# A change to a kernel

A Trainium2 kernel in raw Bass. Each change is traced through the code before it is run; then its result is given, and at the end why.

## The inputs

From the reference program:

~~~python
D_MODEL = 1024
BATCH = 1
SEQ = 256
DEPTH = 2
DEC_BATCH = 8
DEC_SEQ = 8
PAST_LEN = 2048
PAGE_SIZE = 128
POOL_GROUPS = 4
POOL_GROUP_DIM = 128
POOL_WIDTH = POOL_GROUPS * POOL_GROUP_DIM
POOL_WINDOWS = (2, 4, 8, 16)
POOL_BUF = max(POOL_WINDOWS) - 1
POOL_OUT_GROUP = D_MODEL // POOL_GROUPS
CONV_WIDTH = 512
CONV_KERNEL = 31
CONV_BUF = CONV_KERNEL - 1
DN_HEADS = 4
DN_DK = 128
DN_DV = 128
DN_QK = DN_HEADS * DN_DK
DN_V = DN_HEADS * DN_DV
QKV_WIDTH = 2 * DN_QK + DN_V
SHORT_KERNEL = 4
SHORT_BUF = SHORT_KERNEL - 1
CHUNK = 64
N_BRANCH = 3
POOL_OFF = 0
CONV_A_OFF = POOL_OFF + POOL_WIDTH
CONV_B_OFF = CONV_A_OFF + CONV_WIDTH
QKV_OFF = CONV_B_OFF + CONV_WIDTH
Z_OFF = QKV_OFF + QKV_WIDTH
DNA_OFF = Z_OFF + DN_V
DNB_OFF = DNA_OFF + DN_HEADS
GATE_OFF = DNB_OFF + DN_HEADS
IN_COLS = GATE_OFF + N_BRANCH * D_MODEL
D_FF = 2816
N_EXPERTS = 8
TOP_K = 2
D_FF_EXPERT = 1408
N_DENSE = (DEPTH + 1) // 2
N_MOE = DEPTH // 2
DEEPNORM_ALPHA = (2 * DEPTH) ** 0.25
~~~

The reference program's inputs, by name, type and shape:

~~~text
x_prompt: float32 [1, 256, 1024]
x_sample: float32 [8, 8, 1024]
state_pool: float32 [2, 8, 15, 512]
state_conv: float32 [2, 8, 30, 512]
state_qkv_conv: float32 [2, 8, 3, 1536]
state_delta: float32 [2, 8, 4, 128, 128]
w_in: float32 [2, 1024, 6664]
w_pool: float32 [2, 4, 128, 256]
pool_scale: float32 [2, 1024]
w_dw: float32 [2, 31, 512]
b_dw: float32 [2, 512]
conv_ln_g: float32 [2, 512]
conv_ln_b: float32 [2, 512]
w_conv_out: float32 [2, 512, 1024]
w_short: float32 [2, 4, 1536]
a_log: float32 [2, 4]
dt_bias: float32 [2, 4]
dn_norm_g: float32 [2, 128]
w_dn_out: float32 [2, 512, 1024]
w_out: float32 [2, 1024, 1024]
ln1_g: float32 [2, 1024]
ln1_b: float32 [2, 1024]
ffn_wg: float32 [1, 1024, 2816]
ffn_wu: float32 [1, 1024, 2816]
ffn_wd: float32 [1, 2816, 1024]
w_router: float32 [1, 1024, 8]
b_router: float32 [1, 8]
moe_wg: float32 [1, 8, 1024, 1408]
moe_wu: float32 [1, 8, 1024, 1408]
moe_wd: float32 [1, 8, 1408, 1024]
ln2_g: float32 [2, 1024]
ln2_b: float32 [2, 1024]
~~~

## The kernel

This version passes the check below. Parts that the changes do not touch are left out, as marked.

~~~python
import numpy as np
DEPTH, D, SEQ, NSEQ, TS = 2, 1024, 256, 8, 8
T = SEQ + NSEQ * TS
KT = D // 128
H = 4
CK, SK_, PB = 31, 4, 15
CB, SB = CK - 1, SK_ - 1
FT = 11
NE = 8
CAP = 128
ALPHA = (2 * DEPTH) ** 0.25
CHUNK = 64
WINDOWS = (2, 4, 8, 16)
GATE_OFF = 3592
UNIT = 1024
# ... lines 16 to 27 left out
NOUT = 6 + 1 + H
# ... lines 29 to 33 left out
WIN = 72
SCAT = 3
PAR = {}
_at = 0
for _n, _w in (("w_dw", 4 * CK), ("b_dw", 4), ("cg", 4), ("cb", 4), ("w_short", 12 * SK_), ("pscale", 8),
               ("dn_g", 1), ("ln1_g", 8), ("ln1_b", 8), ("ln2_g", 8), ("ln2_b", 8), ("a_log", 4), ("dt", 4)):
    PAR[_n] = (_at, _w)
    _at += _w
# ... lines 42 to 48 stand in the diff
    CON[_n] = (_at, _w)
    _at += _w
NCON = _at
def build(nc, io):
    import concourse.bass as bass
    from concourse import mybir
    from contextlib import ExitStack
    f32, f32r = mybir.dt.float32, mybir.dt.float32r
    ALU, ACT, AX = mybir.AluOpType, mybir.ActivationFunctionType, mybir.AxisListType
    ctx = ExitStack()
    with ctx:
        base = (nc.sbuf_base + 31) // 32 * 32
        def size(shape):
            return (int(np.prod(shape[1:])) * 4 + 31) // 32 * 32
        def lay(at, *plan):
            out = []
            for name, shape, dt in plan:
                assert base + at + size(shape) <= nc.sbuf_usable_end, (name, base + at + size(shape))
                out.append(nc.alloc_sbuf_tensor_at(name, shape, dt, offset=base + at))
# ... lines 68 to 74 stand in the diff
            ("raw", [128, 3, 2, UNIT], f32),
            ("Wh", [128, 3, UNIT], f32r), ("Wl", [128, 3, UNIT], f32r),
            ("wsm", [128, 8 * KT + NE * KT + 64], f32),
            ("sq", [128, 2, T], f32), ("std", [128, T], f32), ("rstd", [128, T], f32),
            ("ab", [128, 3, 8], f32),
            ("sc", [128, 9, 3, 4], f32),
            ("gs", [128, 4, 8], f32),
# ... lines 82 to 88 stand in the diff
        wab = wsm[:, WAB:WRT].rearrange("p (k n) -> p k n", n=8)
        wrt = wsm[:, WRT:BRT].rearrange("p (k n) -> p k n", n=NE)
        brt = wsm[:, BRT:BRT + NE]
        assert WRT + NE * (KT - 1) + WIN <= 8 * KT + NE * KT + 64
        (G, EXT) = lay(TOP, ("G", [128, 24, T], f32))
        (cxp, cxs, pxp, pxs, E1) = lay(EXT, ("cxp", [128, H, CB + SEQ], f32), ("cxs", [128, H, NSEQ, CB + TS], f32),
                                       ("pxp", [128, H, PB + SEQ], f32), ("pxs", [128, H, NSEQ, PB + TS], f32))
        (Ss, E2) = lay(EXT, ("Ss", [128, H, NSEQ, 128], f32))
        (qxp, qxs, qh, qT, kT, vT, Z, S, oT, tp, ts, TEMP) = lay(
            max(E1, E2), ("qxp", [128, 2, SB + SEQ], f32), ("qxs", [128, 2, NSEQ, SB + TS], f32),
            ("qh", [128, 12, NSEQ, SB], f32),
            ("qT", [128, H, T], f32), ("kT", [128, H, T], f32), ("vT", [128, H, T], f32), ("Z", [128, H, T], f32),
            ("S", [128, H, 128], f32), ("oT", [128, H, T], f32),
            ("tp", [128, 12, SB], f32), ("ts", [128, 12, NSEQ, SB], f32))
        (NT, YY, vb, kb, eg, aT, decT, dif, cacc, XX, T1, NN, kd, yb, E3) = lay(
            TEMP, *[(n, [128, H, 128], f32) for n in ("NT", "YY", "vb", "kb", "eg", "aT", "decT")],
            ("dif", [128, H, T], f32),
# ... lines 106 to 112 stand in the diff
        (Mh, Ml, E5) = lay(TEMP, ("Mh", [128, KT, T], f32r), ("Ml", [128, KT, T], f32r))
        (fh, fl, fraw, HT) = lay(TOP, ("fh", [128, 3, FUNIT], f32r), ("fl", [128, 3, FUNIT], f32r),
                                 ("fraw", [128, 5, FUNIT], f32))
        (Hh, Hl, acc, gbc, sg, hf, E6) = lay(HT, ("Hh", [128, FT, T], f32r), ("Hl", [128, FT, T], f32r),
                                             ("acc", [128, KT, T], f32), ("gbc", [128, NE, T], f32),
                                             ("sg", [128, 2, T], f32), ("hf", [128, 2, T], f32))
        (gexp, _) = lay(HT, ("gexp", [128, NE, 128], f32))
        (mraw, mh, ml, sg1, ACC) = lay(TOP, ("mraw", [128, MRAW, FUNIT], f32), ("mh", [128, MS, FUNIT], f32r),
                                       ("ml", [128, MS, FUNIT], f32r), ("sg1", [128, FUNIT], f32))
        assert ACC == HT + 2 * size([128, FT, T])
        (yh0, yl0, yh1, rk, rc, _) = lay(ACC + size([128, KT, T]), ("yh0", [128, D], f32r), ("yl0", [128, D], f32r),
                                         ("yh1", [128, D], f32r), ("rk", [128, 5, 3, NE], f32), ("rc", [128, 2, 3, NE, NE], f32))
        (yl1, _) = lay(SQAT, ("yl1", [128, D], f32r))
        assert size([1, D]) <= size([1, NE * KT + 64]) + size([1, 2, T]) + size([1, T])
        yh, yl = (yh0, yh1), (yl0, yl1)
        (sqx, _) = lay(sum(size(s) for s in ([1, NCON], [1, DEPTH, NPAR], [1, KT, T])), ("sqx", [128, KT, T], f32))
        XS = sum(size(s) for s in ([1, NCON], [1, DEPTH, NPAR], [1, KT, T]))
        (xeh, xel, xth, xtl, hTh, hTl, PT, Pm, E7) = lay(
# ... lines 131 to 134 left out
        assert E7 <= XS + 2 * size([1, KT, T]) + 12 * UNIT * 4
        (xg, xs, _) = lay(XS + size([1, 2, KT, 2 * CAP]) + size([1, KT, 2 * CAP]), ("xg", [128, 3, D], f32), ("xs", [128, 3, D], f32))
        (xf, _) = lay(E7 - size([1, FT, CAP]) - size([1, 2, T]) - size([1, 2, 3, 2, CAP]), ("xf", [128, D], f32))
        x_tok = nc.dram_tensor("x_tok", (T + 1, D), f32).ap()
        PS = [ctx.enter_context(nc.psum_tensor(f"ps{i}", [128, 512], f32)) for i in range(8)]
        def sem(name):
            return ctx.enter_context(nc.semaphore(name))
        def C(name, rows=128):
            o, w = CON[name]
            return con[0:rows, o:o + w]
        def ones(rows=128, n=128):
            return C("ones", rows).broadcast_to([rows, n])
        def picked(i):
            o, _ = CON["pick"]
# ... lines 149 to 154 stand in the diff
        def over(ap, n):
            return ap.unsqueeze(1).broadcast_to([ap.shape[0], n, ap.shape[1]])
        def along(ap, n):
            return ap.unsqueeze(2).broadcast_to([ap.shape[0], ap.shape[1], n])
        xa_in, xb_in, par_in, con_in, qh_in = sem("xa_in"), sem("xb_in"), sem("par_in"), sem("con_in"), sem("qh_in")
        state_in, ss_in, out_done = sem("state_in"), sem("ss_in"), sem("out_done")
        raw_in = [sem(f"raw_in{i}") for i in range(3)]
        w_hi, w_lo, unit_done = sem("w_hi"), sem("w_lo"), sem("unit_done")
        first_in, first_hi, first_lo = sem("first_in"), sem("first_hi"), sem("first_lo")
        evict_act, evict_dve = sem("evict_act"), sem("evict_dve")
        hist_zero, vch, ach = sem("hist_zero"), sem("vch"), sem("ach")
# ... lines 166 to 171 stand in the diff
        ln_std, ln_norm, aff_done, caff_done = sem("ln_std"), sem("ln_norm"), sem("aff_done"), sem("caff_done")
        yp_seen = sem("yp_seen")
        csig, csilu = sem("csig"), sem("csilu")
        split_hi, split_lo = sem("split_hi"), sem("split_lo")
# ... lines 176 to 188 left out
        ab_made, ab_moved, rt_made, rt_moved = sem("ab_made"), sem("ab_moved"), sem("rt_made"), sem("rt_moved")
# ... lines 190 to 258 left out
        def shifts(l, w):
            return 16 * l + 8 * (w - 1)
# ... lines 261 to 354 left out
        def _(sp):
# ... lines 356 to 382 left out
            for l in range(DEPTH):
# ... lines 384 to 396 left out
                if l == 0:
                    load_block(l, 1)
                    for dst, src in ((con[:, :], io["con"]), (wrt[:, :, :], io["w_router"]), (brt[:, :], io["b_router"])):
                        sp.dma_start(dst, src).then_inc(con_in, 16)
                for dst, src in ((wab[:, :, :], io["w_ab"][l]), (cxs[:, :, :, :], io["st_conv"][l]),
                                 (pxs[:, :, :, :], io["st_pool"][l])):
                    sp.dma_start(dst, src).then_inc(state_in, 16)
# ... lines 404 to 439 left out
            for m in range(0, KT, 2):
                sp.wait_ge(aff_done, shifts(DEPTH, 1) - KT + m + 2)
# ... lines 442 to 444 left out
        def _(pool):
# ... lines 446 to 453 left out
            def tap(l, i, k):
# ... lines 455 to 459 left out
                pool.tensor_tensor(cacc[:, i, :], cacc[:, i, :], G[:, 20 + n % 4, :], ALU.add).then_inc(tap_added, 1)
            def token_rows():
# ... lines 462 to 464 left out
                for t in range(3):
                    r = rows(t)
                    pool.tensor_tensor(xs[0:r, t, :], xtl[0:r, t, :].bitcast(f32), xth[0:r, t, :].bitcast(f32),
                                       ALU.add).then_inc(tok_sum, 1)
# ... lines 469 to 474 left out
            def fetch(e):
# ... lines 476 to 478 left out
                pool.indirect_dma_start(xg[:, e % 2, :], None, x_tok[:, :],
                                        bass.IndirectOffsetOnAxis(ap=row[:, e:e + 1], axis=0)).then_inc(xg_in[e % 2], 16)
# ... lines 481 to 506 left out
        def _(act):
            steps = [0]
            def link(ins):
                steps[0] += 1
                ins.then_inc(ach, 1)
                act.wait_ge(ach, steps[0])
# ... lines 513 to 526 left out
            def unit(l, u):
# ... lines 528 to 532 left out
                if u < U_AB:
# ... lines 534 to 538 left out
                    if u == 5:
                        act.wait_ge(state_in, 48 * (l + 1))
                        act.wait_ge(par_in, 16)
                        act.wait_ge(con_in, 48)
                    act.activation(qxs[:, u % 2, :, 0:SB], qh[:, u, :, :], ACT.Copy)
                    act.activation(tp[:, u, :], bank[:, SEQ - SB:SEQ], ACT.Copy)
                    act.activation(ts[:, u, :, :], sa[:, :, TS - SB:TS], ACT.Copy).then_inc(tails_done, 1)
                    act.activation(qxp[:, u % 2, SB:], pr, ACT.Copy)
                    act.activation(qxs[:, u % 2, :, SB:], sa, ACT.Copy).then_inc(evict_act, 1)
# ... lines 548 to 581 left out
            def tap(l, i, k):
# ... lines 583 to 592 left out
                ins = act.activation(dst[:, SEQ:T].rearrange("p (b t) -> p b t", b=NSEQ), cxs[:, i, :, k:k + TS], f,
# ... lines 594 to 614 left out
            def ab_part(l, stage):
                if stage == 0:
                    act.wait_ge(ab_made, l + 1)
                    act.activation(std[0:WIN, :], PS[6][0:WIN, 0:T], ACT.Copy).then_inc(ab_moved, 1)
                    return
                act.wait_ge(ab_done, l + 1)
# ... lines 621 to 627 stand in the diff
                act.activation(tmp3[:, 2, 0, :], par[:, l, PAR["a_log"][0]:PAR["a_log"][0] + 4], ACT.Exp).then_inc(ab_act, 1)
                act.activation(sc[:, 1, :, :], ab[:, :, 4:8], ACT.Tanh, scale=0.5).then_inc(ab_act, 1)
            def ln(l, w):
                k, n0 = 8, ln_at(l, w)
# ... lines 632 to 635 left out
                act.activation(warm[:, :], C("ones", 1), ACT.Sqrt)
# ... lines 637 to 642 left out
                if (l, w) == (DEPTH - 1, 2):
                    for m in range(k):
                        act.wait_ge(ln_norm, n0 + m + 1)
                        act.activation(X[:, m, :], X[:, m, :], ACT.Identity, bias=P(l, "ln2_b", m)).then_inc(aff_done, 1)
# ... lines 647 to 654 left out
                for m in range(k):
                    act.wait_ge(ln_norm, n0 + m + 1)
                    act.activation(Xh[:, m, :], X[:, m, :], ACT.Identity, bias=P(l, ("ln1_b", "ln2_b")[w - 1], m))\
# ... lines 658 to 673 left out
            def dsplit(l, i):
# ... lines 675 to 677 left out
                act.activation(dh[:, i, :] if i < 3 else Xh[:, 7, :], dif[:, i, :], ACT.Copy).then_inc(split_hi, 1)
            def csplit(l):
                for m in range(4):
                    act.wait_ge(csilu, l * 4 + m + 1)
                    act.activation(Xh[:, m, :], cacc[:, m, :], ACT.Copy, scale=0.5).then_inc(split_hi, 1)
            def delta(l, t, name):
# ... lines 684 to 698 left out
                elif name == "gc":
# ... lines 700 to 703 left out
                    act.activation(gs[:, :, :], b[:, 16:48].rearrange("p (h n) -> p h n", h=H), ACT.Exp).then_inc(inc, 1)
# ... lines 705 to 725 left out
                elif name == "v":
                    act.activation(vn[0:r, :, :], b[0:r, :].rearrange("p (h n) -> p h n", h=H), ACT.Copy).then_inc(inc, 1)
# ... lines 728 to 739 left out
            def rms(l, h):
                act.wait_ge(o_made, l * 4 + h + 1)
                act.activation(Xh[:, 4 + h, :], oT[:, h, :], ACT.Copy).then_inc(split_hi, 1)
# ... lines 743 to 779 left out
            def router(l):
                act.wait_ge(rt_made, 1)
                act.activation(std[0:WIN, :], PS[6][0:WIN, 0:T], ACT.Copy).then_inc(rt_moved, 1)
# ... lines 783 to 795 left out
            def experts():
# ... lines 797 to 821 left out
                for n in range(MT):
# ... lines 823 to 827 left out
                    if (i == 4 and e == 0) or (i == 7 and e % 2 == 0 and e < NE - 2):
                        p = 0 if i == 4 else e // 2 + 1
                        act.wait_ge(m_gs, p + 1)
                        act.activation(gslot[:, 2 * p:2 * p + 2], PS[3][:, 0:4:2], ACT.Copy).then_inc(m_gsc, 1)
# ... lines 832 to 851 left out
            for m in range(KT):
                if m % 4 == 0:
                    act.wait_ge(xa_in if m < 4 else xb_in, 16)
                act.activation(Xh[:, m, :], X[:, m, :], ACT.Copy).then_inc(split_hi, 1)
                if m % 4 == 3:
                    head(m // 4)
            for l in range(DEPTH):
# ... lines 859 to 887 left out
                else:
                    router(l)
                    experts()
                    with act.If(overflow(act)):
                        act.wait_ge(m_acc, 4 * NE)
                        for m in range(KT):
                            act.activation(Xh[:, m, :], X[:, m, :], ACT.Copy).then_inc(split_hi, 1)
# ... lines 895 to 898 left out
        def _(pe):
# ... lines 900 to 903 left out
            def part(l, u, p):
# ... lines 905 to 922 left out
                elif u == U_YP:
                    for m in (2 * p, 2 * p + 1):
# ... lines 925 to 927 left out
                        xh, xl = (dh[:, p, :], dl[:, p, :]) if p < 3 else (Xh[:, 7, :], Xl[:, 7, :])
# ... lines 929 to 933 left out
                else:
# ... lines 935 to 938 left out
                    for k in (2 * (p % 2), 2 * (p % 2) + 1):
# ... lines 940 to 942 left out
                        ins = mm3(gbank(l, g + m)[:, 0:T], hi[:, c], lo[:, c], Xh[:, k0 + k, :], Xl[:, k0 + k, :],
# ... lines 944 to 946 left out
            def ssq(l, i):
                if (l, i) == (0, 0):
                    pe.wait_ge(con_in, 48)
                pe.wait_ge(sqr_done, l * 8 + i + 1)
# ... lines 951 to 958 stand in the diff
            def by_token(bank, done):
                for t in range(3):
                    ins = pe.transpose(bank[0:rows(t), WIN * t:WIN * t + WIN], std[0:WIN, cols(t)], C("ident", WIN)[:, 0:WIN])
# ... lines 962 to 969 stand in the diff
            def ln(l, w):
                k, n0 = 8, ln_at(l, w)
                if w == 1:
                    pe.wait_ge(*read(l, 2, "s31"))
# ... lines 974 to 977 left out
                pe.matmul(PS[6][:, 0:T], ones(), rstd[:, :], start=True, stop=True).then_inc(ln_sum, 1)
                for m in range(k):
                    pe.wait_ge(ln_sq, n0 + m + 1)
                    pe.matmul(PS[7][:, 0:T], ones(), sqx[:, m, :], start=(m == 0), stop=(m == k - 1))\
                        .then_inc(ln_sqs, 1)
            def delta(l, t, name):
# ... lines 984 to 988 left out
                cum = C("cum_" + p)
                heads = range(H)
# ... lines 991 to 993 left out
                if name == "cm":
                    for m in range(4):
                        pe.wait_ge(*conved(l, m))
                        ins = pe.matmul(b[:, 0:T], ones(), cacc[:, m, :], start=(m == 0), stop=(m == 3))
                elif name == "cv":
                    for m in range(4):
                        pe.wait_ge(ln_sq, ln_at(l, 0) + m + 1)
                        ins = pe.matmul(b[:, 0:T], ones(), sq[:, m % 2, :], start=(m == 0), stop=(m == 3))
                        if m < 3:
                            ins.then_inc(ln_sqs, 1)
                elif name == "rs":
                    for h in heads:
                        pe.wait_ge(rms_sq, l * 4 + h + 1)
                        ins = pe.matmul(b[:, 0:T], picked(h), sq[:, h % 2, :], start=(h == 0), stop=(h == H - 1))
# ... lines 1008 to 1015 stand in the diff
                elif name == "gc":
                    pe.wait_ge(gb_made, l * 3 + t + 1)
                    for at, name_ in ((0, "cum_"), (4, "blk_")):
                        o = CON[name_ + p][0]
                        pe.matmul(b[:, at:at + 4], con[:, o:o + 128], sc[:, 0, t, :], start=True, stop=True)
                    for h in heads:
                        ins = pe.matmul(b[:, 16 + 8 * h:24 + 8 * h], gb[:, h, :], C("ind_" + p), start=True, stop=True)
# ... lines 1023 to 1025 left out
                elif name in ("kt", "vt"):
# ... lines 1027 to 1030 left out
                    for h in heads:
                        ins = pe.transpose(out4(h, r, 128), src[:, h, cs], C("ident"))
# ... lines 1033 to 1039 left out
                elif name == "NT":
                    pe.wait_ge(*read(l, t, "G"))
                    for h in heads:
                        ins = pe.transpose(b[0:r, 128 * h:128 * h + 128], NN[:, h, 0:r], C("ident"))
# ... lines 1044 to 1349 left out
        def _(dve):
# ... lines 1351 to 1355 left out
            def link(ins):
                dve.wait_ge(vch, step(ins))
            def seqs(ap):
                return ap.rearrange("p (b t) -> p b t", b=NSEQ)
            def qconv(l, i):
# ... lines 1361 to 1364 left out
                for k in range(SK_):
                    w = P(l, "w_short", SK_ * i + k)
                    for part in (0, 1):
                        src = qxp[:, s, k:k + SEQ] if part == 0 else qxs[:, s, :, k:k + TS]
                        out = dst[:, 0:SEQ] if part == 0 else seqs(dst[:, SEQ:T])
                        if k:
                            dve.wait_ge(vch, last[part])
                            ins = dve.scalar_tensor_tensor(out=out, in0=src, scalar=w, in1=out, op0=ALU.mult, op1=ALU.add)
# ... lines 1373 to 1379 left out
            def qact(l, i):
# ... lines 1381 to 1383 left out
                dve.scalar_tensor_tensor(out=dst, in0=yb[:, i % 2, :], scalar=1.0, in1=dst, op0=ALU.add, op1=ALU.mult)\
                    .then_inc(qs_done, 1)
            def glu(l, i):
                dve.wait_ge(*evicted(l, U_AB + 2 * i + 1))
                link(dve.scalar_tensor_tensor(out=cxp[:, i, CB:], in0=std[:, 0:SEQ], scalar=1.0, in1=cxp[:, i, CB:],
                                              op0=ALU.add, op1=ALU.mult))
                dve.scalar_tensor_tensor(out=cxs[:, i, :, CB:], in0=seqs(std[:, SEQ:T]), scalar=1.0,
                                         in1=cxs[:, i, :, CB:], op0=ALU.add, op1=ALU.mult).then_inc(glu_done, 1)
            def z_silu(l, i):
                dve.wait_ge(*evicted(l, U_Z + i))
                dve.scalar_tensor_tensor(out=Z[:, i, :], in0=sq[:, i % 2, :], scalar=1.0, in1=Z[:, i, :],
                                         op0=ALU.add, op1=ALU.mult).then_inc(z_done, 1)
# ... lines 1396 to 1413 stand in the diff
                d, levels = dif[:, i, :], WINDOWS[i].bit_length() - 1
                src = pxp[:, i, :] if part == 0 else pxs[:, i, :, :]
                def at(ap, a, b):
                    return ap[:, a:b] if part == 0 else ap[:, :, a:b]
                bufs = [pw[:, q, :] if part == 0 else pw[:, q, 0:NSEQ * n].rearrange("p (b t) -> p b t", b=NSEQ)
# ... lines 1419 to 1426 left out
                if s < levels:
                    lo, cur = 2 ** (s + 1) - 1, bufs[(s - 1) % 2] if s else src
                    ins = dve.tensor_tensor(at(bufs[s % 2], lo, n), at(cur, lo, n), at(cur, lo - 2 ** s, n - 2 ** s), ALU.add)
                elif s == levels:
                    out = d[:, 0:SEQ] if part == 0 else seqs(d[:, SEQ:T])
                    ins = dve.scalar_tensor_tensor(out=out, in0=at(whole_sum, PB, n), scalar=1.0 / w, in1=at(src, PB, n),
                                                   op0=ALU.mult, op1=ALU.subtract)
# ... lines 1434 to 1436 left out
                else:
                    ins = dve.tensor_tensor(d[:, 0:16], spare, src[:, PB:PB + 16], ALU.subtract)
# ... lines 1439 to 1442 left out
            def frest(e, i):
                w = UNIT if i < 2 * FT else FUNIT
                dve.wait_ge(f_hi, e * FU + (i + 1))
                dve.tensor_tensor(fl[:, i % 3, 0:w], fraw[:, i % 5, 0:w],
                                  fh[:, i % 3, 0:w].bitcast(f32), ALU.subtract).then_inc(f_lo, 1)
            def ln(l, w):
# ... lines 1449 to 1451 left out
                for m in range(k):
# ... lines 1453 to 1456 left out
                    dve.scalar_tensor_tensor(out=src[:, m, :], in0=PS[6][:, 0:T], scalar=-1.0 / (128 * k), in1=src[:, m, :],
                                             op0=ALU.mult, op1=ALU.add).then_inc(ln_cent, 1)
# ... lines 1459 to 1468 left out
                def shifted(m):
                    dve.wait_ge(ln_norm, n0 + m + 1)
                    dve.tensor_scalar(X[:, m, :], X[:, m, :], P(l, bias, m), None, ALU.add).then_inc(aff_done, 1)
                def rest(m):
                    dve.wait_ge(split_hi, split(l, "x1" if w == 1 else "x2", m))
                    dve.scalar_tensor_tensor(out=Xl[:, m, :], in0=X[:, m, :], scalar=P(l, bias, m),
                                             in1=Xh[:, m, :].bitcast(f32), op0=ALU.add, op1=ALU.subtract).then_inc(split_lo, 1)
# ... lines 1476 to 1498 left out
            def acc_start(l):
                dve.wait_ge(aff_done, shifts(l, 2))
                dve.tensor_scalar(acc[:, :, :], X[:, :, :], ALPHA, None, ALU.mult).then_inc(acc_init, 1)
            def cnorm(l, stage):
                n0 = ln_at(l, 0)
                if stage == 0:
                    dve.wait_ge(*read(l, 2, "cv"))
                    dve.wait_ge(ln_cent, n0 + 4)
                    link(dve.reciprocal(rstd[:, :], std[:, :]))
                    for m in range(4):
                        dve.tensor_tensor(cacc[:, m, :], cacc[:, m, :], rstd[:, :], ALU.mult).then_inc(ln_norm, 1)
                if stage == 3:
                    for m in range(4):
                        dve.wait_ge(csig, l * 4 + m + 1)
                        dve.scalar_tensor_tensor(out=cacc[:, m, :], in0=sq[:, m % 2, :], scalar=1.0, in1=cacc[:, m, :],
                                                 op0=ALU.add, op1=ALU.mult).then_inc(csilu, 1)
            def dsplit(l, i):
                dve.wait_ge(split_hi, split(l, "d", i))
                lo, hi = (dl[:, i, :], dh[:, i, :]) if i < 3 else (Xl[:, 7, :], Xh[:, 7, :])
                dve.tensor_tensor(lo, dif[:, i, :], hi.bitcast(f32), ALU.subtract).then_inc(split_lo, 1)
            def csplit(l):
                for m in range(4):
                    dve.wait_ge(split_hi, split(l, "c", m))
                    dve.scalar_tensor_tensor(out=Xl[:, m, :], in0=cacc[:, m, :], scalar=0.5,
# ... lines 1523 to 1529 stand in the diff
            def delta(l, t, name):
                j, r = number(l, t, name), rows(t)
                b = dbank(j)
                n4 = {"kt": 128, "vt": 128, "p0": 128, "p1": 128, "s0": 128, "s1": 128}.get(name, r)
                b4 = b[:, 0:4 * n4].rearrange("p (h n) -> p h n", h=H)
# ... lines 1535 to 1540 left out
                def lev(s, n="lev"):
                    o = CON[n][0] + 128 * s
                    return over(con[0:r, o:o + r], H)
# ... lines 1544 to 1549 left out
                elif name == "rs":
                    dve.wait_ge(*read(l, t, "rs"))
                    dve.reciprocal(rstd[:, :], std[:, :]).then_inc(rms_inv, 1)
# ... lines 1553 to 1557 left out
                elif name == "cm":
                    for m in range(4):
                        dve.wait_ge(*conved(l, m))
                        ins = dve.scalar_tensor_tensor(out=cacc[:, m, :], in0=b[:, 0:T], scalar=-1.0 / 512,
                                                       in1=cacc[:, m, :], op0=ALU.mult, op1=ALU.add)
# ... lines 1563 to 1567 left out
                elif name == "gc":
                    dve.wait_ge(*read(l, t, "gc"))
                    dve.tensor_tensor(scal(7), scal(4), scal(3), ALU.subtract).then_inc(dif_made, 1)
# ... lines 1571 to 1590 left out
                    dve.tensor_tensor(XX[0:r, :, 0:r], XX[0:r, :, 0:r], over(C("ident", r)[:, 0:r], H), ALU.add)\
# ... lines 1592 to 1603 left out
                    dve.tensor_tensor(YY[0:r, :, 0:r], YY[0:r, :, 0:r], over(C("ident", r)[:, 0:r], H), ALU.add)\
# ... lines 1605 to 1607 left out
                elif name[0] in "xy":
# ... lines 1609 to 1614 left out
                    dve.tensor_tensor(m[0:r, :, 0:r], m[0:r, :, 0:r], b4[0:r], ALU.add).then_inc(inc, 1)
                elif name in ("p0", "p1"):
                    q = slice(64 * int(name[1]), 64 * int(name[1]) + 64)
                    dve.wait_ge(*read(l, t, "u"))
                    dve.tensor_tensor(vn[q, :, :], uu[q, :, :], b4[q], ALU.subtract).then_inc(inc, 1)
# ... lines 1620 to 1628 left out
                elif name == "p":
                    dve.wait_ge(*read(l, t, "u"))
                    both = b[:, :].rearrange("p (h i a n) -> p h i a n", h=H, i=NSEQ, a=2)
                    at = [a.rearrange("p h (i n) -> p h i n", i=NSEQ) for a in (uu[:, :, 0:r], oT[:, :, cols(t)])]
                    dve.tensor_copy(at[1], both[:, :, :, 1, :])
                    dve.tensor_tensor(at[0], at[0], both[:, :, :, 0, :], ALU.subtract).then_inc(inc, 1)
                elif name == "o":
                    dve.wait_ge(*read(l, t, "p"))
                    dve.tensor_tensor(oT[:, :, cols(t)], oT[:, :, cols(t)], b4, ALU.add).then_inc(inc, 1)
# ... lines 1638 to 1657 left out
            def wrest(n):
                if n >= DEPTH * NU:
                    return
                if n == 0:
                    for c, made, done in ((slice(0, UNIT // 2), first_hi, first_lo), (slice(UNIT // 2, UNIT), w_hi, w_lo)):
                        dve.wait_ge(made, 1)
                        dve.tensor_tensor(Wl[:, 0, c], raw[:, 0, 0, c], Wh[:, 0, c].bitcast(f32), ALU.subtract).then_inc(done, 1)
# ... lines 1665 to 1668 left out
                dve.tensor_tensor(Wl[:, n % 3, :], raw[:, b % 3, u % 2, :],
                                  Wh[:, n % 3, :].bitcast(f32), ALU.subtract).then_inc(w_lo, 1)
            def part(l, u, p):
# ... lines 1672 to 1675 left out
                for m in (2 * p, 2 * p + 1):
                    dve.wait_ge(*evicted(l, FIRST[U_YP] + m))
                    dve.scalar_tensor_tensor(out=G[:, m, :], in0=G[:, m, :], scalar=1.0, in1=yb[:, m % 2, :],
                                             op0=ALU.add, op1=ALU.mult).then_inc(yp_done, 1)
            def branch(l, u, gate0, last_branch):
# ... lines 1681 to 1683 left out
                for i in range(2):
                    g = FIRST[u] + i
                    m = 2 * (u - (U_YD if last_branch else U_YC)) + i
                    dve.scalar_tensor_tensor(out=tt[:, i, :], in0=G[:, gate0 + m, :], scalar=1.0, in1=gbank(l, g)[:, 0:T],
                                             op0=ALU.add, op1=ALU.mult).then_inc(evict_dve, 1)
# ... lines 1689 to 1694 left out
            def mix(l, m):
                dve.wait_ge(split_hi, split(l, "m", m))
                dve.tensor_tensor(Ml[:, m, :], G[:, m, :], Mh[:, m, :].bitcast(f32), ALU.subtract).then_inc(split_lo, 1)
            def unit(l, u):
# ... lines 1699 to 1704 left out
                elif u >= U_WO:
                    m = u - U_WO
                    dve.wait_ge(unit_done, l * NU + u + 1)
                    dve.scalar_tensor_tensor(out=X[:, m, :], in0=X[:, m, :], scalar=2 * ALPHA, in1=gbank(l, FIRST[u])[:, 0:T],
                                             op0=ALU.mult, op1=ALU.add).then_inc(evict_dve, 1)
            def ffn(l):
                lo, hi = e_range(l)
                def rest(e, j):
                    dve.wait_ge(f_hhi, e * FT + (j + 1))
                    dve.tensor_tensor(Hl[:, j, :], hf[:, j % 2, :], Hh[:, j, :].bitcast(f32), ALU.subtract).then_inc(f_hlo, 1)
                def one(e, last):
# ... lines 1716 to 1735 left out
                    for m in range(8):
                        dve.wait_ge(f_done, e * FU + (3 + 2 * FT + m + 1))
                        dve.wait_ge(f_dev, e * 8 + (m + 1))
                        dve.tensor_tensor(acc[:, m, :], acc[:, m, :], PS[(2 * FT + m) % 6][:, 0:T], ALU.add).then_inc(f_dev, 1)
# ... lines 1740 to 1751 left out
            def router(l):
# ... lines 1753 to 1772 left out
                dve.tensor_tensor(ex, lg, mx.broadcast_to([128, 3, NE]), ALU.subtract).then_inc(rt_top, 1)
# ... lines 1774 to 1788 left out
            def mlo(n):
                w = mwidth(n % MN)
                dve.wait_ge(m_hi, n + 1)
                dve.tensor_tensor(ml[:, n % MS, 0:w], mraw[:, n % MRAW, 0:w],
                                  mh[:, n % MS, 0:w].bitcast(f32), ALU.subtract).then_inc(m_lo, 1)
            def experts(l):
                def x_rest(half):
                    for t in range(3):
                        q, s = 3 * half + t, slice(512 * half, 512 * half + 512)
                        dve.wait_ge(xt_act, q + 1)
                        dve.tensor_tensor(xtl[0:rows(t), t, s], PS[q][0:rows(t), :], xth[0:rows(t), t, s].bitcast(f32),
                                          ALU.subtract).then_inc(xt_dve, 1)
# ... lines 1801 to 1805 left out
                def turned(e, n):
                    dve.wait_ge(m_xea, 2 * e + n + 1)
                    own = slice(CAP * (e % 2), CAP * (e % 2) + CAP)
                    dve.tensor_tensor(xel[:, 4 * n:4 * n + 4, own], PS[n if e else 3 + n][:, :].rearrange("p (k n) -> p k n", k=4),
                                      xeh[:, 0, 4 * n:4 * n + 4, own].bitcast(f32), ALU.subtract).then_inc(m_xev, 1)
                def slot_rows(p):
                    dve.wait_ge(m_gsc, p + 1)
                    dve.tensor_copy(row[:, 2 * p:2 * p + 2], PS[3][:, 1:4:2]).then_inc(m_row, 1)
                def y_rest(e):
                    for c in range(2):
                        dve.wait_ge(m_yhi, 2 * e + c + 1)
                        s = slice(512 * c, 512 * c + 512)
                        dve.scalar_tensor_tensor(out=yl[e % 2][:, s], in0=PS[6 + c][:, :], scalar=gslot[:, e:e + 1],
                                                 in1=yh[e % 2][:, s].bitcast(f32), op0=ALU.mult, op1=ALU.subtract).then_inc(m_ylo, 1)
                def add(pair, m):
                    dve.wait_ge(m_sc, 8 * pair + m + 1)
                    dve.tensor_tensor(acc[:, m, :], acc[:, m, :], PS[6 + m % 2][:, 0:T], ALU.add).then_inc(m_acc, 1)
# ... lines 1823 to 1830 left out
                dve.tensor_scalar(flag[:, :], rk[:, 1, 0, 0:1], CAP + 0.5, None, ALU.is_gt).then_inc(flag_made, 1)
# ... lines 1832 to 1836 left out
                for n in range(MT):
# ... lines 1838 to 1855 left out
                    if i == MG + MU - 1:
# ... lines 1857 to 1865 left out
                        for c in range(3):
# ... lines 1867 to 1870 left out
                            dve.tensor_tensor(hTl[:, 4 * c:4 * c + k, :],
                                              PS[3 + c][:, 0:128 * k].rearrange("p (k n) -> p k n", k=k),
                                              hTh[:, 4 * c:4 * c + k, :].bitcast(f32), ALU.subtract).then_inc(m_tlo, 1)
# ... lines 1874 to 1877 left out
                for m in range(8):
                    add(NE // 2 - 1, m)
# ... lines 1880 to 1882 left out
            for m in range(KT):
                dve.wait_ge(split_hi, m + 1)
                dve.tensor_tensor(Xl[:, m, :], X[:, m, :], Xh[:, m, :].bitcast(f32), ALU.subtract).then_inc(split_lo, 1)
# ... lines 1886 to 1888 left out
            for l in range(DEPTH):
                for kind, x in steps_of(l):
                    if kind == "part":
                        part(l, *x)
                    elif kind == "unit":
                        unit(l, x)
                    elif kind == "qconv":
                        qconv(l, x)
                    elif kind == "qact":
# ... lines 1898 to 1903 stand in the diff
                    elif kind == "root":
                        root(l)
                    elif kind == "pool":
                        pool(l, *x)
# ... lines 1908 to 1932 left out
                else:
                    router(l)
                    experts(l)
                    with dve.If(overflow(dve)):
                        dve.wait_ge(asum, 2 * (KT - 1))
                        acc_start(l)
                        for m in range(KT):
                            dve.wait_ge(split_hi, split(l, "x1", m))
                            dve.tensor_tensor(Xl[:, m, :], X[:, m, :], Xh[:, m, :].bitcast(f32), ALU.subtract)\
# ... lines 1942 to 1946 left out
def _constants():
    i, j = np.arange(128)[:, None], np.arange(128)[None, :]
    out = np.zeros((128, NCON), np.float32)
    def put(name, a):
        o, w = CON[name]
# ... lines 1952 to 1958 stand in the diff
        put("cum_" + p, (same & (a <= b)).astype(np.float32))
        put("blk_" + p, same.astype(np.float32))
        put("strict_" + p, (same & (a > b)).astype(np.float32))
        put("ind_" + p, (a // c == np.arange(8)[None]).astype(np.float32))
    lev = [((i >> (s + 1)) == (j >> (s + 1))) & ((i >> s) & 1 == 1) & ((j >> s) & 1 == 0) for s in range(6)]
    put("lev", np.stack(lev, 1).astype(np.float32))
    put("lev0t", lev[0].T.astype(np.float32))
    put("invcnt", np.tile(np.concatenate([1.0 / np.minimum(np.arange(16) + 1, w) for w in WINDOWS]).astype(np.float32), (128, 1)))
    put("upto", (i <= j).astype(np.float32))
    put("tok", i + 128 * np.arange(3)[None, :] + 1)
    put("slot", np.tile(np.arange(1, 129, dtype=np.float32), (128, 1)))
    put("before", np.tile((np.arange(NE)[None, :] < np.arange(NE)[:, None]).astype(np.float32).ravel(), (128, 1)))
    return out
def _tiles(a):
    return np.moveaxis(a.reshape(a.shape[:-1] + (-1, 128)), -1, 0)
def kernel(**inputs):
# ... lines 1975 to 1977 left out
    a = {k: np.asarray(v) for k, v in inputs.items()}
# ... lines 1979 to 1982 left out
    x = np.concatenate([a["x_prompt"][0], a["x_sample"].reshape(-1, D)], 0)
    mix, wab = [], []
    for l in L:
        w = a["w_in"][l]
        pool, ca, cb, qkv, z = w[:, 0:512], w[:, 512:1024], w[:, 1024:1536], w[:, 1536:3072], w[:, 3072:3584]
        ab = np.stack([units(ca), units(cb)], 2).reshape(128, 8, UNIT)
        mix.append(np.concatenate([
            units(qkv), ab, units(pool), units(z), units(w[:, GATE_OFF:]),
# ... lines 1991 to 2047 left out
~~~

## The check

Each version is built for the chip and then run in the instruction-level simulator with its race detector on. The run must end, and the outputs must be finite and agree with the reference within bounds. A version can fail by a data race, a semaphore race, a deadlock, NaN or inf, wrong values, a read of memory that it has not written, or a refusal by the build. The simulator fills memory that was never written with NaN and refuses most reads of bytes that still belong to an earlier tile.

## Change 1, to the kernel above

~~~diff
--- before.py
+++ after.py
@@ -42,7 +42,7 @@
 NPAR = _at
 CON = {}
 _at = 0
-for _n, _w in (("ident", 128), ("ones", 1), ("pick", 15), ("cum_p", 128), ("blk_p", 128), ("strict_p", 128), ("cum_s", 64),
+for _n, _w in (("ident", 128), ("ones", 1), ("pick", 47), ("cum_p", 128), ("blk_p", 128), ("strict_p", 128), ("cum_s", 64),
                ("blk_s", 64), ("strict_s", 64), ("ind_p", 8), ("ind_s", 8), ("lev", 6 * 128), ("lev0t", 128),
                ("invcnt", 64), ("before", 64),
                ("upto", 128), ("slot", 128), ("tok", 3)):
@@ -68,7 +68,7 @@
                 at += size(shape)
             return out + [at]
         (con, par, X, Xh, Xl, raw, Wh, Wl, wsm, sq, std, rstd, ab, sc, gs, tmp3, gate, posm,
-         gslot, flag, warm, row, TOP) = lay(
+         gslot, flag, warm, row, two, TOP) = lay(
             0, ("con", [128, NCON], f32), ("par", [128, DEPTH, NPAR], f32),
             ("X", [128, KT, T], f32),
             ("Xh", [128, KT, T], f32r), ("Xl", [128, KT, T], f32r),
@@ -82,7 +82,7 @@
             ("tmp3", [128, 3, 3, 4], f32),
             ("gate", [128, 3, NE + 1], f32), ("posm", [128, 3, NE + 1], f32),
             ("gslot", [128, NE], f32), ("flag", [128, 1], mybir.dt.int32), ("warm", [1, 1], f32),
-            ("row", [128, NE], mybir.dt.int32))
+            ("row", [128, NE], mybir.dt.int32), ("two", [128, 8], f32r))
         SQAT = sum(size(s) for s in ([1, NCON], [1, DEPTH, NPAR], [1, KT, T], [1, KT, T], [1, KT, T], [1, 3, 2, UNIT],
                                      [1, 3, UNIT], [1, 3, UNIT], [1, KT, 8]))
         WAB, WRT, BRT = 0, 8 * KT, 8 * KT + NE * KT
@@ -106,7 +106,10 @@
             ("cacc", [128, H, T], f32), *[(n, [128, H, 128], f32) for n in ("XX", "T1", "NN", "kd")],
             ("yb", [128, 2, T], f32))
         gb, dec, uu, wT, vn, tt = XX, YY, XX, T1, NN, yb
+        (wpair, _) = lay(TEMP, ("wpair", [128, 16 * (KT - 1) + WIN], f32r))
+        (npair, _) = lay(TEMP - size([1, 12, NSEQ, SB]) - size([1, 12, SB]) - size([1, H, T]), ("npair", [128, T], f32r))
         (vblk, _) = lay(E3 - size([1, 2, T]) - 4 * size([1, H, 128]), ("vblk", [128, NSEQ, 128], f32))
+        wcols = wpair[:, 0:16 * KT].rearrange("p (k a n) -> p k a n", a=2, n=8)
         (pw, _) = lay(max(E1, E2), ("pw", [128, 2, PB + SEQ], f32))
         (dh, _) = lay(max(E1, E2), ("dh", [128, 3, T], f32r))
         (dl, _) = lay(TEMP + 7 * size([1, H, 128]), ("dl", [128, 3, T], f32r))
@@ -149,6 +152,8 @@
             return con[:, o + 7 - i:o + 135 - i]
         def spread(i):
             return C("ident")[:, i:i + 1].broadcast_to([128, 128])
+        def both(i):
+            return two[:, i:i + 1].broadcast_to([128, 128])
         def P(l, name, i=0):
             o, _ = PAR[name]
             return par[:, l, o + i:o + i + 1]
@@ -166,6 +171,7 @@
         qc_done, qt_done, qs_done, sqr_done = sem("qc_done"), sem("qt_done"), sem("qs_done"), sem("sqr_done")
         ssq_done, nrm_root, nrm_inv = sem("ssq_done"), sem("nrm_root"), sem("nrm_inv")
         tails_done = sem("tails_done")
+        two_made, wpair_made, npair_made = sem("two_made"), sem("wpair_made"), sem("npair_made")
         ab_done, ab_copied, ab_act, ab_dve = sem("ab_done"), sem("ab_copied"), sem("ab_act"), sem("ab_dve")
         glu_done, tap_made, tap_added, z_done, d_made = sem("glu_done"), sem("tap_made"), sem("tap_added"), sem("z_done"), sem("d_made")
         ln_sum, ln_cent, ln_sq, ln_sqs = sem("ln_sum"), sem("ln_cent"), sem("ln_sq"), sem("ln_sqs")
@@ -621,7 +627,7 @@
                 for t in range(3):
                     ins = act.activation(ab[0:rows(t), t, :], PS[7][0:rows(t), WIN * t:WIN * t + 8], ACT.Copy)
                 ins.then_inc(ab_copied, 1)
-                act.wait_ge(ab_dve, 2 * l + 1)
+                act.wait_ge(ab_dve, 3 * l + 2)
                 link(act.activation(tmp3[:, 1, :, :], tmp3[:, 0, :, :], ACT.Abs))
                 link(act.activation(tmp3[:, 1, :, :], tmp3[:, 1, :, :], ACT.Exp, scale=-1.0))
                 act.activation(tmp3[:, 1, :, :], tmp3[:, 1, :, :], ACT.Ln, bias=1.0).then_inc(ab_act, 1)
@@ -951,8 +957,7 @@
                 pe.matmul(PS[4][:, 0:T], picked(i), sq[:, i % 2, :], start=(i == 0), stop=(i == 7)).then_inc(ssq_done, 1)
             def eight(at, bank, x_ready, made):
                 for k in range(KT):
-                    if x_ready:
-                        pe.wait_ge(aff_done, x_ready + k + 1)
+                    pe.wait_ge(aff_done, x_ready + k + 1)
                     ins = pe.matmul(bank[0:WIN, 0:T], wsm[:, at + 8 * k:at + 8 * k + WIN], X[:, k, :], start=(k == 0),
                                     stop=(k == KT - 1))
                 ins.then_inc(made, 1)
@@ -962,8 +967,12 @@
                 ins.then_inc(done, 1)
             def ab_part(l, stage):
                 if stage == 0:
-                    pe.wait_ge(state_in, 48 * (l + 1))
-                    eight(WAB, PS[6], shifts(l, 1) - KT if l else 0, ab_made)
+                    pe.wait_ge(wpair_made, l + 1)
+                    for k in range(KT):
+                        w = wpair[:, 16 * k:16 * k + WIN]
+                        pe.matmul(PS[6][0:WIN, 0:T], w, Xl[:, k, :], start=(k == 0), stop=False)
+                        ins = pe.matmul(PS[6][0:WIN, 0:T], w, Xh[:, k, :], start=False, stop=(k == KT - 1))
+                    ins.then_inc(ab_made, 1)
                 else:
                     pe.wait_ge(ab_moved, l + 1)
                     by_token(PS[7], ab_done)
@@ -1008,8 +1017,8 @@
                         if h < 2:
                             ins.then_inc(rms_sum, 1)
                 elif name[0] == "n":
-                    pe.wait_ge(nrm_inv, l + 1)
-                    ins = pe.matmul(b[:, 0:T], spread(int(name[1])), rstd[:, :], start=True, stop=True)
+                    pe.wait_ge(npair_made, l + 1)
+                    ins = pe.matmul(b[:, 0:T], both(int(name[1])), npair[:, :], start=True, stop=True)
                 elif name[0] == "b":
                     pe.wait_ge(rms_inv, l + 1)
                     ins = pe.matmul(b[:, 0:T], spread(int(name[1])), rstd[:, :], start=True, stop=True)
@@ -1396,18 +1405,37 @@
             def ab_part(l):
                 a = PAR["dt"][0]
                 dve.wait_ge(ab_copied, l + 1)
+                low = PS[7][:, 0:3 * WIN].rearrange("p (t n) -> p t n", t=3)[:, :, 8:16]
+                dve.tensor_tensor(ab[:, 0:2, :], ab[:, 0:2, :], low[:, 0:2, :], ALU.add)
+                dve.tensor_tensor(ab[0:64, 2, :], ab[0:64, 2, :], low[0:64, 2, :], ALU.add).then_inc(ab_dve, 1)
+                dve.wait_ge(ab_dve, 3 * l + 1)
                 dve.tensor_tensor(tmp3[:, 0, :, :], ab[:, :, 0:4], over(par[:, l, a:a + 4], 3), ALU.add).then_inc(ab_dve, 1)
                 dve.wait_ge(ab_act, 3 * l + 3)
-                dve.wait_ge(ab_dve, 2 * l + 1)
+                dve.wait_ge(ab_dve, 3 * l + 2)
                 link(dve.scalar_tensor_tensor(out=tmp3[:, 1, :, :], in0=tmp3[:, 0, :, :], scalar=0.0, in1=tmp3[:, 1, :, :],
                                               op0=ALU.max, op1=ALU.add))
                 link(dve.scalar_tensor_tensor(out=sc[:, 0, :, :], in0=tmp3[:, 1, :, :], scalar=-1.0,
                                               in1=over(tmp3[:, 2, 0, :], 3), op0=ALU.mult, op1=ALU.mult))
                 link(dve.tensor_scalar(sc[:, 1, :, :], sc[:, 1, :, :], 0.5, 0.5, ALU.mult, ALU.add))
                 dve.tensor_scalar(sc[:, 2, :, :], sc[:, 1, :, :], 0.5, None, ALU.mult).then_inc(ab_dve, 1)
+            def weight_pairs(l):
+                dve.wait_ge(state_in, 48 * (l + 1))
+                if l:
+                    dve.wait_ge(ab_made, l)
+                else:
+                    dve.wait_ge(con_in, 48)
+                    link(dve.memset(wpair[:, 16 * KT:].bitcast(f32), 0.0))
+                    dve.tensor_tensor(two[:, :], C("ident")[:, 0:8], C("ident")[:, 32:40], ALU.add).then_inc(two_made, 1)
+                link(dve.tensor_copy(wcols[:, :, 0, :], wab[:, :, :]))
+                dve.tensor_tensor(wcols[:, :, 1, :], wab[:, :, :], wcols[:, :, 0, :].bitcast(f32), ALU.subtract)\
+                    .then_inc(wpair_made, 1)
             def root(l):
                 dve.wait_ge(nrm_root, l + 1)
                 dve.reciprocal(rstd[:, :], std[:, :]).then_inc(nrm_inv, 1)
+                dve.wait_ge(nrm_inv, l + 1)
+                link(dve.tensor_copy(npair[:, :], rstd[:, :]))
+                dve.tensor_tensor(npair[32:40, :], rstd[32:40, :], npair[32:40, :].bitcast(f32), ALU.subtract)\
+                    .then_inc(npair_made, 1)
             summed = [0]
             def pool(l, i, part, s):
                 w, n = WINDOWS[i], PB + (SEQ if part == 0 else TS)
@@ -1523,7 +1551,7 @@
                                              in1=Xh[:, m, :].bitcast(f32), op0=ALU.mult, op1=ALU.subtract)\
                         .then_inc(split_lo, 1)
             def decays_along(l, t):
-                dve.wait_ge(ab_dve, 2 * l + 2)
+                dve.wait_ge(ab_dve, 3 * l + 3)
                 if t:
                     dve.wait_ge(*read(l, t - 1, "p1"))
                 dve.tensor_copy(gb[:, :, :], along(sc[:, 0, t, :], 128)).then_inc(gb_made, 1)
@@ -1898,6 +1926,8 @@
                         qact(l, x)
                     elif kind == "glu":
                         glu(l, x)
+                    elif (kind, x) == ("ab", 0):
+                        weight_pairs(l)
                     elif (kind, x) == ("ab", 1):
                         ab_part(l)
                         decays_along(l, 0)
@@ -1952,7 +1982,7 @@
         out[:a.shape[0], o:o + w] = a.reshape(a.shape[0], w)
     put("ident", (i == j).astype(np.float32))
     put("ones", np.ones((128, 1), np.float32))
-    put("pick", np.tile((np.arange(15) == 7).astype(np.float32), (128, 1)))
+    put("pick", np.tile((np.arange(47) % 32 == 7).astype(np.float32), (128, 1)))
     for p, n, c in (("p", 128, CHUNK), ("s", 64, TS)):
         a, b = i[:n], j[:, :n]
         same = a // c == b // c
~~~

### Trace

1. The hunks in order.
- CON: "pick" grows from 15 to 47 columns.
- Layout: `two` [128, 8] f32r after `row`. Overlays: `wpair` at TEMP, `npair` at the start of `oT`, and the view `wcols`.
- `both(i)`: a zero-step view of `two`. Semaphores `two_made`, `wpair_made`, `npair_made`.
- ACT `ab_part`: wait on `ab_dve` 3l+2 instead of 2l+1.
- PE `eight`: unconditional `aff_done` wait. PE `ab_part`: f32r products of `wpair` with `Xl`, `Xh` into PS[6]; the `state_in` wait goes.
- PE "n": `both`, `npair`, `npair_made` replace `spread`, `rstd`, `nrm_inv`.
- DVE `ab_part`: two adds reading PS[7] columns 8..15; three `ab_dve` increments. `weight_pairs` is new; `root` makes `npair`; `decays_along` waits 3l+3; dispatch gains ("ab", 0).
- Constant: ones at columns 7 and 39 of "pick".

2. `picked(i)` is `con[:, o + 7 - i:o + 135 - i]`, so output row j takes column 7-i+j. For i=0, columns 7 and 39 give rows 0 and 32; for i=3, rows 3 and 35; for i=7, rows 7 and 39. Each squared sum therefore lands in rows i and 32+i of PS[4]. "cum_p" enters at row 40 or later, so it does not touch these.

3. Do the other rows poison the product? Rows 8..31 of PS[4] now sum to exactly zero; formerly row 8 at i=0 met column 0 of "cum_p". Without an epsilon the root would be 0, its reciprocal inf, and inf times a zero weight NaN. The ACT root line is left out. Under "rs", rows 4..7 were already zero in the passing version and passed through `reciprocal` and `spread`, so that root has an epsilon; the "n" root cannot be read. This remains a risk, not a finding.

4. `two` is `ident[:, 0:8] + ident[:, 32:40]`: column i has ones in rows i and 32+i. `npair` is a rounded copy of `rstd`, then rows 32..39 become `rstd` minus the copy. The "n" product gives hi(i) + lo(32+i), and step 2 makes the two `rstd` rows equal. Correct. The subtract has all operands starting at partition 32, one quadrant, and `link` waits on the copy first. The reciprocal is waited on by `nrm_inv` l+1.

5. `two_made` has no waiter. Can PE read `two` too early? PE waits on `npair_made`, raised by a later DVE instruction. The Trainium skill's PSUM page makes the VectorE queue strict FIFO, and its VectorE page says the next op does not start until the pipe empties. It warns that this does not make a same-engine read safe, but DVE does not read `two`. Between them stand further DVE writes with completed waits (`link(dve.tensor_copy(wcols...))`). The step list, and with it the place of `root` against ("ab", 0), is left out; q and k columns come first while the pair step is tied to ab. This position is a second unseen point.

6. `wpair` widths: 16*7 + 72 = 184. k=0 reads 0..71, k=3 48..119, k=7 112..183. `wcols` fills 0..127 and the memset 128..183, so layer 0 has every byte written. Output rows 0..7 are the high weights, 8..15 the low, the rest unused. With both `Xl` and `Xh` the sum of the two groups is (Wh+Wl)(Xh+Xl). `start` is only at k=0 on the `Xl` product, `stop` on the last `Xh` one: one group in PS[6].

7. Layer 1 skips the memset. Who owns columns 128..183 then? TEMP also lies under `NT`, `Mh` and, by step 10's sums, layer 0's `Hl`: written finite data. It reaches only rows 16 and up, never read after the transpose. Is the layer 1 overwrite ordered? DVE has already consumed layer 0's FFN banks behind `f_done`, and `ab_made` l covers the earlier `wpair` reads. `NT` is rewritten only after "gc", which needs `gb_made`, hence `ab_made`. Closed.

8. `npair` equals `oT[:, 0, :]`: TEMP minus 1152, 160 and 5120 is the start of `oT`. `oT` gets values only once normalised q and k exist, that is after the "n" products were evicted. Layer 1's write follows layer 0's consumption of `oT`. Closed on dataflow.

9. Removed waits. PE no longer waits on `state_in`; DVE waits `48 * (l + 1)` and `con_in` 48, and PE inherits both through `wpair_made`, including `ident` for the transposes. The reload of `wab` may rest on `ab_made`, which now implies the DVE reads. `Xh` and `Xl` are already needed for all k by the earlier q/k/v units. Later writers of `Xh` follow input units behind ab, as far as printed. `eight` now serves the router alone. DVE waiting at ("ab", 0) needs only DMAs and older reads, so no cycle shows.

10. Space, in bytes. `con` 2051*4 = 8204, padded 8224; `par` 1888; X, Xh, Xl 30720; `raw` 24576; Wh, Wl 24576; `wsm` 768; sq/std/rstd 5120; ab/sc/gs/tmp3 832; gate/posm 256; five small ones 160. TOP = 97120. G gives EXT = 127840, E1 = 144560, TEMP = 177456, E3 = 212784. If FUNIT is 11*128 = 1408, HT = 159072 and E6 = 212832. With 208 KiB usable, 212992, the base may be at most 160 bytes. The change cost 160 of an earlier 320. The base is not printed, so refusal is possible but not shown.

11. `ab_dve` per layer: low add 1, dt add 2, final 3. Layer 0: DVE waits 1, ACT waits 2, `decays_along` waits 3; layer 1: 4, 5, 6. The first add, on t=0 and 1, has no increment but precedes the counted one in FIFO. Each add takes one PSUM input, and `low` rows 0..63 for t=2 match the transposed rows. ACT's Tanh on `ab` comes behind the 3l+2 wait. All agree.

12. PS[7] is now read by DVE after `ab_copied`. Can PE refill the bank first? If PE's next PS[7] write waited only on `ab_copied`, it would collide. The bank map of `delta` is left out. "gc" waits on `gb_made`, which DVE raises after these reads; "n" waits on `npair_made`, also later if `root` follows ab. "ln" is much later. No printed line gives an unordered write.

13. Operands: `two` as a zero-step f32r stationary and a 72-column f32r stationary; the Trainium skill does not say either is barred. `memset` uses a `bitcast(f32)` view.

14. Weighing: the arithmetic, counts and overlays agree. Remaining risks include the space base (step 10), PS[7] reuse (step 12) and the "n" epsilon (step 3). The riskiest new access is the DVE read of PS[7]; for "gc" the closing line is `pe.wait_ge(gb_made, l * 3 + t + 1)`. The forecast is a pass, with moderate confidence.

Verdict before the run: it passes the check (chance of passing: 66 in 100).

### Result

The version read memory that it had not written, or went out of bounds.

~~~text
RuntimeError: Attempt to read data for sbuf tensor wpair_103 (id: 60) accessed memory that's potentially conflicting with
  - Hl_115 (line 67, 
~~~

## Trying a fix

The message refuses a read of `wpair` (`wpair_103`) over bytes that belong to `Hl` (`Hl_115`); it is cut inside the text about `Hl`, and line 67 goes with that tensor. By step 10's sums `Hl` spans 173152 to 187232 and `wpair` starts at TEMP = 177456, inside it. Layer 0's FFN writes `Hl` over all of `wpair`. Layer 1's `wcols` writes take back columns 0..127 only, because the change put the memset of `wpair[:, 16 * KT:]` in the `else` for layer 0. PE's slices at k = 4 to 7 reach past column 127, up to 183. Step 7 saw these leftovers and closed the point because they are finite, but ownership decides. The repair must write the tail in each layer, behind `ab_made`. `npair` is written whole each layer, and `two` is not overlaid.

~~~diff
--- before.py
+++ after.py
@@ -1425,6 +1425,6 @@
                 else:
                     dve.wait_ge(con_in, 48)
-                    link(dve.memset(wpair[:, 16 * KT:].bitcast(f32), 0.0))
                     dve.tensor_tensor(two[:, :], C("ident")[:, 0:8], C("ident")[:, 32:40], ALU.add).then_inc(two_made, 1)
+                link(dve.memset(wpair[:, 16 * KT:].bitcast(f32), 0.0))
                 link(dve.tensor_copy(wcols[:, :, 0, :], wab[:, :, :]))
                 dve.tensor_tensor(wcols[:, :, 1, :], wab[:, :, :], wcols[:, :, 0, :].bitcast(f32), ALU.subtract)\
~~~

Every layer now writes columns 0..183 before `wpair_made`, so PE reads only bytes of `wpair`. The layer 1 memset stands behind the same waits as the `wcols` writes, and both lie in row 3 of `Hl`, so it needs no new ordering. `link` counts its own step, and no tile grows. What remains is a fault that the refusal hid in layer 1: reuse of PS[7], the reload of `wab`, or the final values. A pass is likely. Chance of passing: 83 in 100.

The patched version passed the check.

The run confirms the cause, and the patch cures the fault: the pad is now written in both layers before the product (not run on a chip). It gives up no part of the change and adds one memset in layer 1. "TEMP = 177456" is false: `pxp` pads to 4352 bytes, so TEMP is 177472. The span of `Hl` takes FUNIT, a left-out value, as 1408.

## Why change 1 failed

The deciding rule is the check's own: most reads of bytes that still belong to an earlier tile are refused, this one among them. Before the change the padded window stayed inside `wsm`, which `Hl` does not overlay.

On a chip (not run) the pad would hold finite `Hl` values. They reach only product rows 16 and up, hence columns of PS[7] that are not read, so only the checker objects.

The trace in hindsight. Step 7 went wrong. It visited the right place, "Layer 1 skips the memset", and closed it because the bytes were "written finite data" that reaches only rows never used. That shows that the numbers stay right, but the check judges the read itself, whatever becomes of the result. The `if l:` branch, the width `16 * (KT - 1) + WIN` against `16 * KT`, and step 10's address sums for HT and TEMP, with its `FUNIT` of 1408, were enough to show the refusal. Step 14 repeated the error with "overlays agree".

Step 10 also has a slip: `pxp` is 4336 bytes, which pads to 4352, so E1 is 144576, TEMP 177472 and E3 212800, each 16 more than it gives. E6 remains the larger end, so its space limit of 160 bytes stands.

Step 9 asked what the removed waits had ordered, but not what the old place of the operand had protected. The old read, `wsm[:, at + 8 * k:at + 8 * k + WIN]`, also ran past its weights, but it stayed inside `wsm`, whose bytes no tile of layer 0 shares by the printed layout (`yl1` lies over part of it, in the experts of layer 1).

Step 5 took the pipe drain as a general order. The Trainium skill's VectorE page adds that a next op which is not held starts earlier.

The patched version passed, so the risks left open in steps 3, 5, 10 and 12, namely the epsilon, the place of `root`, the base and the reuse of PS[7], did not come true in the check.

To carry over. When an operand that reads a padded window moves into an overlaid buffer, check for every layer, not only the first, that the pad is written under the new name after the last tile that used those bytes, even if the padded results are discarded.
